# Hybrid gated convolution and gated linear attention block, prompt and samples

A Trainium2 kernel in raw Bass, and a series of changes to it. Each change is traced through the code, then its result is given.

The kernel normalises the token rows, transposes them on the tensor engine through `acc` into `act_y`, and then runs weight units through a loop over heads, with the 36 entries of `STEPS` per head. For each unit the sync queue loads weights into `raw[par]`, the scalar engine rounds them into `w_hi[par]`, the vector engine subtracts the remainder into `w_lo[par]`, and the tensor engine accumulates the product in `acc[par]`. The counters `raw_in`, `hi_ready`, `lo_ready` and `unit_done` order these stages, while `act_freed` and `dve_freed` report that a reader has finished with an accumulator. Unit 0 is the low-rank forget code, which is split into `w_hi[0]`, multiplied by `forget_code`, and summed in `lr_t` before the loop. The vector constants and the convolution state arrive over the pool queue, are turned through `bank`, and are copied into `cvec` and `conv_state`.

## The inputs

The reference program's inputs, by name, type and shape:

~~~text
x_prompt: float32 [1, 512, 2048]
x_sample: float32 [8, 8, 2048]
state_conv: float32 [1, 8, 2, 2048]
state_gla: float32 [1, 8, 4, 256, 512]
norm_g: float32 [1, 2048]
w_in: float32 [1, 2048, 18448]
conv_w: float32 [1, 3, 2048]
w_alpha2: float32 [1, 16, 1024]
b_alpha: float32 [1, 1024]
gla_norm_g: float32 [1, 512]
w_branch_a: float32 [1, 2048, 2048]
w_branch_b: float32 [1, 2048, 2048]
w_out: float32 [1, 2048, 2048]
final_norm_g: float32 [2048]
~~~

## The kernel

This version passes the check below. Parts that the changes do not touch are left out, as marked.

~~~python
from contextlib import ExitStack
import concourse.bass as bass
from concourse import mybir
ALU = mybir.AluOpType
ACT = mybir.ActivationFunctionType
AX_X = mybir.AxisListType.X
F32 = mybir.dt.float32
F32R = mybir.dt.float32r
U8 = mybir.dt.uint8
P = 128
EPS = 1e-6
TAU = 16.0
LEVELS = [64, 32, 16, 8, 4, 2, 1]
NLEVEL = len(LEVELS) + 1
STEPS = (["q"] * 2 + ["k"] * 2 + ["v"] * 4 + ["conv_c", "conv_x", "conv_b", "conv_g"] * 4
         + ["gla_gate"] * 4 + ["gate_a"] * 4 + ["gate_b"] * 4)
NSTEP = len(STEPS)
LAST_READER = {"q": "act", "k": "act", "v": "act", "conv_c": "act", "gate_a": "act", "gate_b": "act",
               "conv_x": "dve", "conv_b": "dve", "conv_g": "dve", "gla_gate": "dve"}
def hybrid_kernel(nc, x_prompt, x_sample, state_conv, state_gla, norm_g, w_in, conv_w, w_alpha2,
                  b_alpha, gla_norm_g, w_branch_a, w_branch_b, w_out, final_norm_g,
                  const_f32,
                  y_prompt, y_sample, new_conv_prompt, new_gla_prompt, new_conv_sample, new_gla_sample):
    D = x_prompt.shape[2]
    TP = x_prompt.shape[1]
    NS, LS = x_sample.shape[0], x_sample.shape[1]
    TS = NS * LS
    T = TP + TS
    H, DK, DV = state_gla.shape[2:]
    RANK = w_alpha2.shape[1]
    KT = D // P
    NT = TP // P
    KK, VV = DK // P, DV // P
    CH = KT // H
    UNIT = KT * P
    LR_LO = 32
    XA_STEP = 3
    SCALED_BY_DVE, SCALED_BY_ACT = (0, 1, 2), (3, 4)
    HALF = T // 2
    LAST = T - P
    S0 = P - TS
    NB = NT + NS
# ... lines 43 to 55 left out
    za_d = nc.dram_tensor("za_d", [KT, P, 2, T], F32R, kind="Internal").ap()
    zb_d = nc.dram_tensor("zb_d", [KT, P, 2, T], F32R, kind="Internal").ap()
    gate_d = nc.dram_tensor("gate_d", [2, KT, P, T], F32, kind="Internal").ap()
    ma_d = nc.dram_tensor("ma_d", [KT, P, T], F32, kind="Internal").ap()
    ctx = ExitStack()
    with ctx:
# ... lines 62 to 64 left out
        ctx.enter_context(nc.sbuf_tensor("arena", [P, arena_bytes // 4], F32))
        size = {F32: 4, F32R: 4, U8: 1}
        cursor = {"at": base}
        def put(name, shape, dt):
            t = nc.alloc_sbuf_tensor_at(name, shape, dt, offset=cursor["at"])
            n = size[dt]
            for s in shape[1:]:
                n *= s
            cursor["at"] += (n + 31) // 32 * 32
            return t
# ... lines 75 to 113 left out
        z_tile = put("z_tile", [P, 2, T], F32R)
        u_tile = put("u_tile", [P, TP + 2 + NS * (LS + 2)], F32)
        ssq = put("ssq", [P, P], F32)
        rstd = put("rstd", [P, P], F32)
        decay_end = put("decay_end", [P, KK, NB], F32)
        w2h = put("w2h", [LR_LO + RANK, DK], F32)
        conv_tail = put("conv_tail", [P, CH, 2 * NS + 2], F32)
        cursor["at"] = max(cursor["at"], staging_end)
        lr_t = put("lr_t", [P, T], F32)
        cvec = put("cvec", [P, 64], F32)
        conv_state = put("conv_state", [P, KT, 2 * NS], F32)
        masks = put("masks", [P, NLEVEL, P], U8)
# ... lines 126 to 129 left out
        acc = [ctx.enter_context(nc.psum_tensor(f"acc{n}", [P, 1024], F32)) for n in range(2)]
        bank = ctx.enter_context(nc.psum_tensor("bank", [P, 4, 512], F32))
        A0 = 512 - HALF
        cbal, cconv, cgla = 0, 8, 8 + 3 * KT
        NVEC = cgla + VV
        G4 = 4
        NXT = (NT + 1) * (KT // G4)
        S = {}
        def sem(name):
            S[name] = ctx.enter_context(nc.semaphore(name))
            return S[name]
        const_in, ident_in, g_in = sem("const_in"), sem("ident_in"), sem("g_in")
        x_in = [sem(f"x_in{n}") for n in range(NT + 1)]
        raw_in = [sem(f"raw_in{n}") for n in range(2)]
        lr_zero = sem("lr_zero")
        hi_ready, lo_ready, unit_done = sem("hi_ready"), sem("lo_ready"), sem("unit_done")
        act_freed, dve_freed = sem("act_freed"), sem("dve_freed")
        act_self, dve_self, passed = sem("act_self"), sem("dve_self"), sem("passed")
        sq_done, eps_set, rms_in, x_scaled, cst_t, cst_ready = (
            sem(n) for n in ("sq_done", "eps_set", "rms_in", "x_scaled", "cst_t", "cst_ready"))
        xt_done, h_hi, h_lo = sem("xt_done"), sem("h_hi"), sem("h_lo")
        lr_sum, w2_zero = sem("lr_sum"), sem("w2_zero")
        w2_in, logits, abs_done, neg_part, soft_part, cum_ready = (
            sem(n) for n in ("w2_in", "logits", "abs_done", "neg_part", "soft_part", "cum_ready"))
        eb_ready, qe_ready, kd_diff, kd_exp, kd_ready, kd_turned, kd_saved = (
            sem(n) for n in ("eb_ready", "qe_ready", "kd_diff", "kd_exp", "kd_ready", "kd_turned", "kd_saved"))
        lvl_diff, lvl_exp, lvl_ready, gram_done, lvl_merged = (
            sem(n) for n in ("lvl_diff", "lvl_exp", "lvl_ready", "gram_done", "lvl_merged"))
        v_turned, v_saved = sem("v_turned"), sem("v_saved")
        v2_hi, v2_ready = sem("v2_hi"), sem("v2_ready")
        seq_kd, seq_mm, seq_upd = sem("seq_kd"), sem("seq_mm"), sem("seq_upd")
        st_in = [sem(f"st_in{n}") for n in range(2)]
        st_out = [sem(f"st_out{n}") for n in range(2)]
        inter_saved, chunk_mm, chunk_sq, chunk_state, sp_out = (
            sem(n) for n in ("inter_saved", "chunk_mm", "chunk_sq", "chunk_state", "sp_out"))
        ssq_ready, mean_mm, reps_set, o_ready = sem("ssq_ready"), sem("mean_mm"), sem("reps_set"), sem("o_ready")
        cg_sig, z_f32, z_hi, z_out = (
            sem(n) for n in ("cg_sig", "z_f32", "z_hi", "z_out"))
        tail_ready, tail_turned, tail_saved, tail_out = (
            sem(n) for n in ("tail_ready", "tail_turned", "tail_saved", "tail_out"))
# ... lines 170 to 178 left out
        START = 1
        block = ctx.enter_context(nc.Block())
        U_BODY = 1
        U_A = U_BODY + H * NSTEP
        U_B = U_A + KT
        U_O = U_B + KT
        U_END = U_O + KT
        act_upto = [sum(LAST_READER.get(k) == "act" for k in STEPS[:s + 1]) for s in range(NSTEP)]
        dve_upto = [sum(LAST_READER.get(k) == "dve" for k in STEPS[:s + 1]) for s in range(NSTEP)]
        ACT_PER, DVE_PER = act_upto[-1], dve_upto[-1]
        ACT0 = 1
        def wait_turn(eng, s, value):
            eng.wait_ge(s, value)
            eng.sem_inc(passed, 1)
        def load_unit(sp, u, src, par):
            if not isinstance(u, int) or u >= 2:
                wait_turn(sp, lo_ready, u - 1 + START)
            k, c = src.shape[1], src.shape[2]
            sp.dma_start(raw[par][:, :].rearrange("p (k c) -> p k c", k=k), src).then_inc(raw_in[par], 16)
        def round_hi(act, u, par, turns):
            act.wait_ge(raw_in[par], 16 * turns)
            if not isinstance(u, int) or u >= 2:
                act.wait_ge(unit_done, u - 1 + START)
            nc.scalar.activation(w_hi[par][:, :], raw[par][:, :], ACT.Copy).then_inc(hi_ready, 1)
        def subtract_lo(dve, u, par):
            dve.wait_ge(hi_ready, u + 1)
            nc.vector.tensor_tensor(w_lo[par][:, :], raw[par][:, :], w_hi[par][:, :].bitcast(F32),
                                    ALU.subtract).then_inc(lo_ready, 1)
        PASSES = ((0, 0), (0, 1), (1, 0))
        def channel_unit(pe, u, par, x, last_tile=None):
            pe.wait_ge(lo_ready, u + 1 + START)
            out = acc[par]
            for k in range(KT):
# ... lines 212 to 220 left out
        def par_of(s):
            return (U_BODY + s) % 2
        def turns_of(i, u_lit, per):
            return (per // 2) * i + (u_lit // 2 + 1)
        @block.sync
        def _(sp):
            sp.dma_start(ident[:, :], const_f32[:, 0:P]).then_inc(ident_in, 16)
            sp.dma_start(x_rows[:, 0, :], x_prompt[0, 0:P, :]).then_inc(x_in[0], 16)
            sp.dma_start(g_rows[:, :], norm_g[0].partition_broadcast(P)).then_inc(g_in, 16)
# ... lines 230 to 232 left out
            sp.wait_ge(lr_zero, 1)
            sp.dma_start(raw[0][:, :].rearrange("p (k c) -> p k c", k=KT)[:, :, 0:RANK],
                         w_in_k[:, :, c_lr:c_lr + RANK]).then_inc(raw_in[0], 16)
            def step_src(i, s):
                kind = STEPS[s]
# ... lines 238 to 256 left out
                sp.wait_ge(y_dve, SCALED_BY_DVE.index(t) + 1)
                sp.dma_start(y_prompt[0, t * P:(t + 1) * P, :], resid[:, t, :]).then_inc(y_out_sp, 16)
            sp.wait_ge(y_out_sp, 16 * len(SCALED_BY_DVE))
        @block.gpsimd
        def _(pool):
            nc.gpsimd.memset(raw[0][:, :], 0.0).then_inc(lr_zero, 1)
            pool.dma_start(vec_rows[cbal:cbal + 8, :], b_alpha[0].rearrange("(k p) -> k p", p=P)).then_inc(const_in, 16)
            pool.dma_start(vec_rows[cconv:cconv + 3 * KT, :],
                           conv_w[0].rearrange("j (k p) -> (j k) p", p=P)).then_inc(const_in, 16)
            pool.dma_start(vec_rows[cgla:cgla + VV, :],
                           gla_norm_g[0].rearrange("(k p) -> k p", p=P)).then_inc(const_in, 16)
            pool.dma_start(conv_rows[:, :], state_conv[0].rearrange("s r d -> (s r) d")).then_inc(const_in, 16)
            pool.dma_start(reset[:, :], const_f32[:, P:P + T]).then_inc(const_in, 16)
            pool.dma_start(seq_sel[:, :], const_f32[:, P + T:P + T + NS]).then_inc(const_in, 16)
            mask_stage = mix_tile[:, :, :].rearrange("p a t -> p (a t)")[:, 0:NLEVEL * P]
            pool.dma_start(mask_stage, const_f32[:, P + T + NS:P + T + NS + NLEVEL * P]).then_inc(const_in, 16)
            pool.wait_ge(const_in, 16 * 7)
            pool.wait_ge(xt_done, NXT)
            pool.wait_ge(cst_ready, 1)
            nc.gpsimd.memset(w2h[:, :], 0.0).then_inc(w2_zero, 1)
            pool.wait_ge(w2_zero, 1)
            def head(i, last):
                for r0 in (0, LR_LO):
                    pool.dma_start(w2h[r0:r0 + RANK, :], w_alpha2[0, :, bass.ds(i * DK, DK)]).then_inc(w2_in, 16)
                def load_state(j):
                    if j >= 2:
                        wait_turn(pool, st_out[j % 2], i * (8 * NS) + 16 * (j // 2))
                    pool.dma_start(states[:, j % 2, :, :],
                                   state_gla[0, j, bass.ds(i, 1), :, :].rearrange("h (k p) v -> p (h k) v", p=P)
                                   ).then_inc(st_in[j % 2], 16)
                def wait_z(m):
                    step = STEPS.index("conv_g") + 4 * m if m < 4 else STEPS.index("gla_gate") + m - 4
                    wait_turn(pool, dve_freed, i * DVE_PER + dve_upto[step] + START)
                load_state(0)
                load_state(1)
                for j in range(NS):
                    wait_turn(pool, seq_upd, i * NS + (j + 1))
# ... lines 294 to 320 left out
                for n in range(8):
                    wait_turn(pool, act_freed, i * ACT_PER + (ACT0 + act_upto[STEPS.index("gate_a") + n]) + START)
                    pool.dma_start(gate_d[n // 4, bass.ds(i * CH + n % 4, 1)].rearrange("k p t -> p (k t)"),
                                   gate_tile[:, n % 2, :]).then_inc(gate_out[n % 2], 16)
# ... lines 325 to 357 left out
            def next_b(i, n):
                wait_turn(pool, mix_lo, i * 2 + (n + 1))
                pool.dma_start(mix_tile[:, n, :], ma_d[bass.ds(i * 2 + (n + 2), 1)].rearrange("k p t -> p (k t)")
                               ).then_inc(ma_in[n], 16)
                pool.dma_start(gate_tile[:, n, :], gate_d[1, bass.ds(i * 2 + (n + 2), 1)].rearrange("k p t -> p (k t)")
                               ).then_inc(gate_in[n], 16)
# ... lines 364 to 367 left out
            for t in range(NT):
                pool.dma_start(resid[:, t, :], x_prompt[0, t * P:(t + 1) * P, :]).then_inc(resid_in, 16)
            pool.dma_start(resid[0:S0, NT, :], x_prompt[0, LAST:TP, :]).then_inc(resid_in, 16)
            pool.dma_start(resid[S0:P, NT, :], xs_rows).then_inc(resid_in, 16)
            pool.dma_start(gfin[:, :], final_norm_g.partition_broadcast(P)).then_inc(resid_in, 16)
# ... lines 373 to 379 left out
        def queries(tokens, l):
            if l == len(LEVELS):
                return tokens
            B = LEVELS[l]
            return tokens.rearrange("p (c n) -> p c n", n=2 * B)[:, :, B:2 * B]
        def prompt_blocks(t, n):
            return t[:, :, 0:TP].rearrange("p k (c n) -> p k c n", n=n)
        def sample_blocks(t, n):
            return t[:, :, TP:T].rearrange("p k (c n) -> p k c n", n=n)
        def lr_parts(h):
            prompt = bank[:, 2:4, :].rearrange("p b (q h t) -> p (b q) h t", q=2, h=2)
            return prompt[:, :, h, :], bank[:, 0, h * TS:(h + 1) * TS]
        @block.scalar
        def _(act):
            A = nc.scalar.activation
            act.sem_inc(act_freed, START)
            def row_root(t):
                n = P if t < NT else TS
                act.wait_ge(x_in[t], 16)
                if t:
                    act.wait_ge(sq_done, t)
                A(w_lo[1][0:n, :], x_rows[0:n, t, :], ACT.Square,
                  accum_out=stat[0:n, t:t + 1]).then_inc(sq_done, 1)
                act.wait_ge(sq_done, t + 1)
                A(stat[0:n, 16 + t:17 + t], stat[0:n, t:t + 1], ACT.Sqrt, bias=eps[0:n, :], scale=1.0 / D
                  ).then_inc(rms_in, 1)
            act.wait_ge(eps_set, 1)
            row_root(0)
            row_root(1)
            for t in range(NT + 1):
                if t + 2 <= NT:
                    row_root(t + 2)
                if t == 1:
                    round_hi(act, 0, 0, 1)
                n = P if t < NT else TS
                for g in range(KT // G4):
                    act.wait_ge(xt_done, t * (KT // G4) + g + 1)
                    A(act_y[:, g * G4:(g + 1) * G4, 0, t * P:t * P + n],
                      acc[g // 2][:, g % 2 * 512:g % 2 * 512 + G4 * n].rearrange("p (k t) -> p k t", k=G4),
                      ACT.Copy).then_inc(h_hi, 1)
            round_hi(act, 1, 1, 1)
            act.wait_ge(unit_done, 1 + START)
            A(lr_t[:, 0:TP].rearrange("p (c t) -> p c t", c=NT), lr_parts(0)[0], ACT.Copy)
            A(lr_t[:, TP:T], lr_parts(0)[1], ACT.Copy).then_inc(act_freed, 1)
            with act.Fori(0, H) as i:
                for s, kind in enumerate(STEPS):
                    n = s - STEPS.index(kind)
                    u1 = i * NSTEP + (U_BODY + s + 1)
                    round_hi(act, u1, par_of(s + 1), turns_of(i, U_BODY + s + 1, NSTEP))
                    par = par_of(s)
                    out = acc[par][:, A0:A0 + T]
                    act.wait_ge(unit_done, i * NSTEP + (U_BODY + s + 1) + START)
                    if kind == "q":
                        A(qk[:, 0, n, :], out, ACT.Copy, scale=DK ** -0.5).then_inc(act_freed, 1)
                    if kind == "k":
                        A(qk[:, 1, n, :], out, ACT.Copy).then_inc(act_freed, 1)
                    if kind == "v":
                        if n < 2:
                            act.wait_ge(dve_freed, i * DVE_PER + START)
                        else:
                            act.wait_ge(v_turned, i * VV + (n - 1))
                        A(mix_tile[:, n % 2, :], out, ACT.Copy).then_inc(act_freed, 1)
                    if kind in ("conv_c", "conv_g", "gla_gate"):
                        act.wait_ge(dve_freed, i * DVE_PER + dve_upto[s - 1] + START)
                    if s == 8:
                        act.wait_ge(v_turned, i * VV + (VV - 1))
                    if kind == "conv_c":
                        A(mix_tile[:, 0, :], out, ACT.Copy).then_inc(act_freed, 1)
                    if kind == "conv_g":
                        A(mix_tile[:, 0, :], out, ACT.Sigmoid).then_inc(cg_sig, 1)
# ... lines 450 to 457 left out
                    if kind in ("gate_a", "gate_b"):
# ... lines 459 to 461 left out
                        else:
                            act.wait_ge(w2_in, i * 32 + 32)
                        A(gate_tile[:, m % 2, :], out, ACT.Sigmoid).then_inc(act_freed, 1)
                    if s == 1:
                        act.wait_ge(logits, i + 1)
# ... lines 467 to 490 left out
                    if 8 <= s < 8 + len(LEVELS):
                        l = s - 8
                        act.wait_ge(lvl_diff, i * len(LEVELS) + (l + 1))
                        for half, sign in ((0, -1), (1, 1)):
                            B = LEVELS[l]
# ... lines 496 to 534 left out
            def squares(m):
                act.wait_ge(out_sum, m + 1 + START)
                if not isinstance(m, int) or m >= 1:
                    act.wait_ge(squared, m)
                for t in range(NT + 1):
                    ins = A(mix_tile[:, :, :].rearrange("p a t -> p (a t)")[:, t * P:(t + 1) * P],
                            resid[:, t, bass.ds(m * P, P)], ACT.Square,
                            accum_out=parts[:, bass.ds(m * (NT + 1) + t, 1)])
                ins.then_inc(squared, 1)
            def out_tiles(i, first, last):
                for n in range(2):
                    u1 = U_O + n + 1
                    if not (last and n == 1):
                        round_hi(act, i * 2 + u1, u1 % 2, turns_of(i, u1, 2))
                    act.wait_ge(unit_done, i * 2 + u1 + START)
                    if not first:
                        act.wait_ge(out_turned, i * 2 + (n - 1))
                    A(gate_tile[:, n, :], acc[(U_O + n) % 2][:, A0:A0 + T], ACT.Copy).then_inc(act_freed, 1)
                    if not (first and n == 0):
                        squares(i * 2 + (n - 1))
# ... lines 555 to 563 left out
            for t in SCALED_BY_ACT:
                A(resid[:, t, :], resid[:, t, :], ACT.Copy, scale=stat[:, 24 + t:25 + t]).then_inc(y_act, 1)
        @block.tensor
        def _(pe):
            pe.sem_inc(unit_done, START)
            pe.wait_ge(ident_in, 16)
            def forget_code(t):
                n = P if t < NT else TS
                out = bank[:, 2 + t // 2, t % 2 * 256:t % 2 * 256 + 2 * n] if t < NT else bank[:, 0, 0:2 * n]
                for k in range(KT):
                    mm = nc.tensor.matmul(out, w_hi[0][:, k * P:(k + 1) * P],
                                          act_y[:, k, :, t * P:t * P + n], start=(k == 0), stop=(k == KT - 1))
                return mm
            for t in range(NT + 1):
                n = P if t < NT else TS
                pe.wait_ge(x_scaled, t + 1)
                for g in range(KT // G4):
                    if t:
                        pe.wait_ge(h_lo, (t - 1) * (KT // G4) + g + 1)
                    for k in range(G4):
                        o = g % 2 * 512 + k * n
                        tr = nc.tensor.transpose(acc[g // 2][:, o:o + n],
                                                 x_rows[0:n, t, (g * G4 + k) * P:(g * G4 + k + 1) * P],
                                                 ident[0:n, 0:n])
                    tr.then_inc(xt_done, 1)
                if t == 1:
                    pe.wait_ge(lo_ready, 1 + START)
                if t:
                    forget_code(t - 1)
            pe.wait_ge(const_in, 16 * 7)
            nc.tensor.transpose(bank[:, 1, 256:256 + NVEC], vec_rows[0:NVEC, :], ident[0:NVEC, 0:NVEC])
            for k in range(KT):
                tr = nc.tensor.transpose(bank[:, 1, k * 2 * NS:(k + 1) * 2 * NS], conv_rows[:, k * P:(k + 1) * P],
                                         ident[0:2 * NS, 0:2 * NS])
            tr.then_inc(cst_t, 1)
            pe.wait_ge(h_lo, NXT)
            forget_code(NT).then_inc(unit_done, 1)
            with pe.Fori(0, H) as i:
                for s, kind in enumerate(STEPS):
                    u, par = i * NSTEP + (U_BODY + s), par_of(s)
                    n = s - STEPS.index(kind)
                    if s >= 2:
                        k2, back = s - 2, 0
                    else:
                        k2, back = s - 2 + NSTEP, 1
                    if LAST_READER[STEPS[k2]] == "act":
                        pe.wait_ge(act_freed, i * ACT_PER + (ACT0 + act_upto[k2] - back * ACT_PER) + START)
                    else:
                        pe.wait_ge(dve_freed, i * DVE_PER + (dve_upto[k2] - back * DVE_PER) + START)
                    channel_unit(pe, u, par, act_y)
                    if s == 1:
                        pe.wait_ge(w2_in, i * 32 + 32)
                        pe.wait_ge(lr_sum, 1)
                        for kk in range(KK):
                            ap = bank[:, 2 * kk:2 * kk + 2, :].rearrange("p b c -> p (b c)")
                            for j in range(2):
                                mm = nc.tensor.matmul(ap[:, A0 + j * HALF:A0 + (j + 1) * HALF],
                                                      w2h[:, kk * P:(kk + 1) * P],
                                                      lr_t[0:LR_LO + RANK, j * HALF:(j + 1) * HALF], start=True, stop=True)
                        mm.then_inc(logits, 1)
                    if 5 <= s <= 8:
                        m = s - 5
                        pe.wait_ge(act_freed, i * ACT_PER + (ACT0 + act_upto[s - 1]) + START)
                        if m == 0:
                            pe.wait_ge(kd_saved, i + 1)
                        if m >= 2:
                            pe.wait_ge(v_saved, i * VV + (m - 1))
                        for c in range(NT + 1):
                            t0 = c * P if c < NT else LAST
                            b, o = 2 * (m % 2) + c // 4, c % 4 * P
                            tr = nc.tensor.transpose(bank[:, b, o:o + P], mix_tile[:, m % 2, t0:t0 + P], ident[:, :])
                        tr.then_inc(v_turned, 1)
                    if s == 4:
# ... lines 637 to 727 left out
            with pe.Fori(0, KT // 2) as i:
                for n in range(2):
                    pe.wait_ge(act_freed, ACT0 + H * ACT_PER + START)
                    if n == 0:
                        pe.wait_ge(dve_freed, i * 2 + (H * DVE_PER - 1) + START)
# ... lines 733 to 740 left out
            def turn_out(m, n, unordered):
                pe.wait_ge(act_freed, m + (ACT0 + H * ACT_PER + 1) + START)
                if unordered:
                    pe.wait_ge(out_sum, m - 1 + START)
                for c in range(NT + 1):
                    t0 = c * P if c < NT else LAST
                    b, o = 2 * n + c // 4, c % 4 * P
                    tr = nc.tensor.transpose(bank[:, b, o:o + P], gate_tile[:, n, t0:t0 + P], ident[:, :])
                tr.then_inc(out_turned, 1)
            def out_tiles(i, first):
                for n in range(2):
                    u = i * 2 + (U_O + n)
                    if first:
                        pe.wait_ge(dve_freed, H * DVE_PER + 2 * KT - 1 + n + START)
                        channel_unit(pe, u, (U_O + n) % 2, act_x, (mix_lo, KT))
                    else:
                        pe.wait_ge(act_freed, i * 2 + (ACT0 + H * ACT_PER + n - 1) + START)
                        channel_unit(pe, u, (U_O + n) % 2, act_x)
                    if not (first and n == 0):
                        turn_out(i * 2 + (n - 1), 1 - n, not first)
# ... lines 761 to 765 left out
        def _(dve):
            V = nc.vector
            for sm in (lo_ready, dve_freed, out_sum):
                dve.sem_inc(sm, START)
            V.memset(eps[:, :], EPS).then_inc(eps_set, 1)
            count = [0]
            base = [0]
            def link(ins):
                count[0] += 1
                ins.then_inc(dve_self, 1)
                dve.wait_ge(dve_self, base[0] + count[0])
            def refined(root, ms, eps_ap, one, two):
                link(V.reciprocal(one, root))
                if eps_ap is None:
                    link(V.tensor_tensor(two, ms, one, ALU.mult))
                else:
                    link(V.scalar_tensor_tensor(out=two, in0=ms, scalar=eps_ap, in1=one, op0=ALU.add, op1=ALU.mult))
                link(V.tensor_tensor(two, two, one, ALU.mult))
                link(V.tensor_scalar(two, two, -0.5, 1.5, ALU.mult, ALU.add))
                link(V.tensor_tensor(one, one, two, ALU.mult))
            V.memset(mean_w[:, :], 1.0 / DV)
            def scale_rows(t):
                n = P if t < NT else TS
                dve.wait_ge(rms_in, t + 1)
                link(V.tensor_scalar(stat[0:n, 8 + t:9 + t], stat[0:n, t:t + 1], 1.0 / D, EPS, ALU.mult, ALU.add))
                refined(stat[0:n, 16 + t:17 + t], stat[0:n, 8 + t:9 + t], None, stat[0:n, 24 + t:25 + t],
                        stat[0:n, 32 + t:33 + t])
                if t == 0:
                    dve.wait_ge(g_in, 16)
                V.scalar_tensor_tensor(out=x_rows[0:n, t, :], in0=x_rows[0:n, t, :], scalar=stat[0:n, 24 + t:25 + t],
                                       in1=g_rows[0:n, :], op0=ALU.mult, op1=ALU.mult).then_inc(x_scaled, 1)
            scale_rows(0)
            for t in range(NT + 1):
                if t < NT:
                    scale_rows(t + 1)
                n = P if t < NT else TS
                for g in range(KT // G4):
                    dve.wait_ge(h_hi, t * (KT // G4) + g + 1)
                    hk = act_y[:, g * G4:(g + 1) * G4, :, t * P:t * P + n]
                    V.tensor_tensor(hk[:, :, 1, :],
                                    acc[g // 2][:, g % 2 * 512:g % 2 * 512 + G4 * n].rearrange("p (k t) -> p k t", k=G4),
                                    hk[:, :, 0, :].bitcast(F32), ALU.subtract).then_inc(h_lo, 1)
                if t == 0:
                    dve.wait_ge(hi_ready, 1)
                    lr_w = w_hi[0][:, :].rearrange("p (k c) -> p k c", k=KT)
                    V.tensor_tensor(lr_w[:, :, LR_LO:LR_LO + RANK],
                                    raw[0][:, :].rearrange("p (k c) -> p k c", k=KT)[:, :, 0:RANK],
                                    lr_w[:, :, 0:RANK].bitcast(F32), ALU.subtract).then_inc(lo_ready, 1)
            subtract_lo(dve, 1, 1)
            dve.wait_ge(const_in, 16 * 7)
            V.tensor_copy(masks[:, :, :].rearrange("p l t -> p (l t)"),
                          mix_tile[:, :, :].rearrange("p a t -> p (a t)")[:, 0:NLEVEL * P])
            dve.wait_ge(cst_t, 1)
            V.tensor_copy(cvec[:, 0:NVEC], bank[:, 1, 256:256 + NVEC])
            V.tensor_copy(conv_state[:, :, :].rearrange("p k r -> p (k r)"), bank[:, 1, 0:KT * 2 * NS]
                          ).then_inc(cst_ready, 1)
            SELF0 = count[0]
            dve.wait_ge(act_freed, ACT0 + START)
            lr_p, lr_s = lr_t[:, 0:TP].rearrange("p (c t) -> p c t", c=NT), lr_t[:, TP:T]
            V.tensor_tensor(lr_p, lr_p, lr_parts(1)[0], ALU.add)
            V.tensor_tensor(lr_s, lr_s, lr_parts(1)[1], ALU.add).then_inc(lr_sum, 1)
            SELF_PER = 56
            with dve.Fori(0, H) as i:
                count[0] = 0
                base[0] = i * SELF_PER + SELF0
                def level_diff(l):
                    B = LEVELS[l]
                    ins = None
                    for view, ok in ((prompt_blocks, True), (sample_blocks, 2 * B <= LS)):
                        if ok:
                            c = view(cum, 2 * B)
                            for kk in range(KK):
                                ref = c[:, kk, :, B - 1:B].to_broadcast(list(c[:, kk].shape))
                                ins = V.tensor_tensor(view(dec, 2 * B)[:, kk], c[:, kk], ref, ALU.subtract)
                    ins.then_inc(lvl_diff, 1)
                def level_mult(l):
                    B = LEVELS[l]
                    tt = T if 2 * B <= LS else TP
                    dve.wait_ge(lvl_exp, i * len(LEVELS) + (l + 1))
                    for half, src in ((0, 1), (1, 0)):
                        for kk in range(KK):
                            a = dec[:, kk, 0:tt].rearrange("p (c n) -> p c n", n=2 * B)[:, :, half * B:(half + 1) * B]
                            b = qk[:, src, kk, 0:tt].rearrange("p (c n) -> p c n", n=2 * B)[:, :, half * B:(half + 1) * B]
                            ins = V.tensor_tensor(a, a, b, ALU.mult)
                    ins.then_inc(lvl_ready, 1)
                for s, kind in enumerate(STEPS):
                    n = s - STEPS.index(kind)
                    par = par_of(s)
                    out = acc[par][:, A0:A0 + T]
                    subtract_lo(dve, i * NSTEP + (U_BODY + s + 1), par_of(s + 1))
                    if 5 <= s <= 8:
                        m = s - 5
# ... lines 858 to 862 left out
                    if kind == "conv_x":
                        c = n // 4
                        if c == 0:
                            V.memset(u_tile[:, 0:2], 0.0)
                        us = u_tile[:, TP + 2:].rearrange("p (s l) -> p s l", s=NS)
                        V.tensor_copy(us[:, :, 0:2], conv_state[:, bass.ds(i * CH + c, 1), :]
                                      .rearrange("p k (s r) -> p (k s) r", r=2))
                        dve.wait_ge(act_freed, i * ACT_PER + (ACT0 + act_upto[s - 1]) + START)
                        dve.wait_ge(unit_done, i * NSTEP + (U_BODY + s + 1) + START)
                        V.tensor_tensor(u_tile[:, 2:TP + 2], mix_tile[:, 0, 0:TP], out[:, 0:TP], ALU.mult)
                        link(V.tensor_tensor(us[:, :, 2:], mix_tile[:, 0, TP:T].rearrange("p (s l) -> p s l", s=NS),
                                             out[:, TP:T].rearrange("p (s l) -> p s l", s=NS), ALU.mult))
# ... lines 875 to 909 left out
                    if kind in ("conv_g", "gla_gate"):
                        dve.wait_ge(z_hi, i * 8 + (m + 1))
                        V.tensor_tensor(z_tile[:, 1, :], mix_tile[:, 1, :], z_tile[:, 0, :].bitcast(F32),
                                        ALU.subtract).then_inc(dve_freed, 1)
                    if s == 1:
                        dve.wait_ge(abs_done, i + 1)
# ... lines 916 to 929 left out
                    if s == 3:
# ... lines 931 to 937 left out
                        dve.wait_ge(kd_exp, i + 1)
                        dve.wait_ge(act_freed, i * ACT_PER + ACT0 + 4 + START)
                        V.tensor_tensor(dec[:, :, :], dec[:, :, :], qk[:, 1, :, :], ALU.mult).then_inc(kd_ready, 1)
                    if s == 8:
# ... lines 942 to 978 left out
                    if 8 <= s <= 15:
# ... lines 980 to 984 left out
                        V.scalar_tensor_tensor(out=kd_seq[0:TS, j % 2, :], in0=kd_rows[S0:P, NT, :],
                                               scalar=seq_sel[S0:P, j:j + 1],
                                               in1=kd_seq[S0:P, j % 2, :].bitcast(F32),
                                               op0=ALU.mult, op1=ALU.subtract).then_inc(seq_kd, 1)
                    if 17 <= s <= 17 + NT:
                        c = s - 17
# ... lines 991 to 1011 left out
                        if c:
# ... lines 1013 to 1018 left out
                            ins.then_inc(o_ready, 1)
                        V.tensor_reduce(ssq[:, 0:w], sq.rearrange("p v t -> p t v"), AX_X, ALU.add).then_inc(ssq_ready, 1)
                    if s == 18 + NT:
                        dve.wait_ge(reps_set, i * (NT + 1) + (NT + 1))
# ... lines 1023 to 1038 left out
            with dve.Fori(0, KT // 2) as i:
                for n in range(2):
# ... lines 1041 to 1047 left out
                    dve.wait_ge(dve_freed, i * 2 + (H * DVE_PER + KT + n + 1) + START)
                    V.tensor_tensor(g, g, mix_tile[:, n, :], ALU.add).then_inc(mix_sum, 1)
                    dve.wait_ge(mix_hi, i * 2 + (n + 1))
                    xk = act_x[:, bass.ds(i * 2 + n, 1), :, :].rearrange("p k h t -> p (k h) t")
                    V.tensor_tensor(xk[:, 1, :], g, xk[:, 0, :].bitcast(F32), ALU.subtract).then_inc(mix_lo, 1)
            def add_turned(m, n):
                dve.wait_ge(out_turned, m + 1)
                two = bank[:, 2 * n:2 * n + 2, :].rearrange("p b c -> p (b c)")
                dst = resid[:, :, bass.ds(m * P, P)]
                V.tensor_tensor(dst, dst, two[:, 0:(NT + 1) * P].rearrange("p (t c) -> p t c", c=P), ALU.add
                                ).then_inc(out_sum, 1)
            def weight(m):
                dve.wait_ge(squared, m + 1)
                dst = resid[:, :, bass.ds(m * P, P)]
                g = gfin[:, bass.ds(m * P, P)].rearrange("p (o c) -> p o c", o=1).to_broadcast([P, NT + 1, P])
                V.tensor_tensor(dst, dst, g, ALU.mult).then_inc(weighted, 1)
            def out_tiles(i, first, last):
                for n in range(2):
                    u1 = U_O + n + 1
                    if not (last and n == 1):
                        subtract_lo(dve, i * 2 + u1, u1 % 2)
                    if first and n == 1:
                        dve.wait_ge(resid_in, 16 * (NT + 3))
                    if not (first and n == 0):
                        add_turned(i * 2 + (n - 1), 1 - n)
                    if not first:
                        weight(i * 2 + (n - 2))
# ... lines 1075 to 1094 left out
_INS = ["x_prompt", "x_sample", "state_conv", "state_gla", "norm_g", "w_in", "conv_w", "w_alpha2", "b_alpha",
# ... lines 1096 to 1110 left out
def kernel(**inputs):
# ... lines 1112 to 1117 left out
    for name in _INS:
        a = _np.ascontiguousarray(inputs[name])
        arrays[f"in_{name}"] = a
        args.append(nc.dram_tensor(f"in_{name}", a.shape, _mybir.dt.from_np(a.dtype), kind="ExternalInput").ap())
# ... lines 1122 to 1125 left out
    args.append(nc.dram_tensor("in_const_f32", a.shape, _mybir.dt.float32, kind="ExternalInput").ap())
# ... lines 1127 to 1129 left out
    for n, shape in enumerate(outs):
        args.append(nc.dram_tensor(f"out_{n}", shape, _mybir.dt.float32, kind="ExternalOutput").ap())
# ... lines 1132 to 1135 left out
~~~

## The check

Each version is built for the chip and then run in the instruction-level simulator with its race detector on. The run must end, and the outputs must be finite and agree with the reference within bounds. A version can fail by a data race (a PSUM bank conflict among them), a semaphore race, a deadlock, NaN or inf, wrong values, a read of memory that it has not written, or a refusal by the build. The simulator fills memory that was never written with NaN and refuses most reads of bytes that still belong to an earlier tile.

## Change 1, to the kernel above

This one passes the check and is taken as given; some later changes start from it.

~~~diff
--- before.py
+++ after.py
@@ -145,8 +145,8 @@
         hi_ready, lo_ready, unit_done = sem("hi_ready"), sem("lo_ready"), sem("unit_done")
         act_freed, dve_freed = sem("act_freed"), sem("dve_freed")
         act_self, dve_self, passed = sem("act_self"), sem("dve_self"), sem("passed")
-        sq_done, eps_set, rms_in, x_scaled, cst_t, cst_ready = (
-            sem(n) for n in ("sq_done", "eps_set", "rms_in", "x_scaled", "cst_t", "cst_ready"))
+        sq_done, eps_set, rms_in, x_scaled, vec_t, vec_ready, cst_t, cst_ready = (
+            sem(n) for n in ("sq_done", "eps_set", "rms_in", "x_scaled", "vec_t", "vec_ready", "cst_t", "cst_ready"))
         xt_done, h_hi, h_lo = sem("xt_done"), sem("h_hi"), sem("h_lo")
         lr_sum, w2_zero = sem("lr_sum"), sem("w2_zero")
         w2_in, logits, abs_done, neg_part, soft_part, cum_ready = (
~~~

## Change 2, on top of change 1

~~~diff
--- before.py
+++ after.py
@@ -148,7 +148,7 @@
         sq_done, eps_set, rms_in, x_scaled, vec_t, vec_ready, cst_t, cst_ready = (
             sem(n) for n in ("sq_done", "eps_set", "rms_in", "x_scaled", "vec_t", "vec_ready", "cst_t", "cst_ready"))
         xt_done, h_hi, h_lo = sem("xt_done"), sem("h_hi"), sem("h_lo")
-        lr_sum, w2_zero = sem("lr_sum"), sem("w2_zero")
+        lr_split, lr_sum, w2_zero = sem("lr_split"), sem("lr_sum"), sem("w2_zero")
         w2_in, logits, abs_done, neg_part, soft_part, cum_ready = (
             sem(n) for n in ("w2_in", "logits", "abs_done", "neg_part", "soft_part", "cum_ready"))
         eb_ready, qe_ready, kd_diff, kd_exp, kd_ready, kd_turned, kd_saved = (
@@ -272,6 +272,7 @@
             pool.dma_start(mask_stage, const_f32[:, P + T + NS:P + T + NS + NLEVEL * P]).then_inc(const_in, 16)
             pool.wait_ge(const_in, 16 * 7)
             pool.wait_ge(xt_done, NXT)
+            pool.wait_ge(vec_ready, 1)
             pool.wait_ge(cst_ready, 1)
             nc.gpsimd.memset(w2h[:, :], 0.0).then_inc(w2_zero, 1)
             pool.wait_ge(w2_zero, 1)
@@ -587,11 +588,11 @@
                                                  ident[0:n, 0:n])
                     tr.then_inc(xt_done, 1)
                 if t == 1:
-                    pe.wait_ge(lo_ready, 1 + START)
+                    pe.wait_ge(lr_split, 1)
                 if t:
                     forget_code(t - 1)
             pe.wait_ge(const_in, 16 * 7)
-            nc.tensor.transpose(bank[:, 1, 256:256 + NVEC], vec_rows[0:NVEC, :], ident[0:NVEC, 0:NVEC])
+            nc.tensor.transpose(bank[:, 0, 256:256 + NVEC], vec_rows[0:NVEC, :], ident[0:NVEC, 0:NVEC]).then_inc(vec_t, 1)
             for k in range(KT):
                 tr = nc.tensor.transpose(bank[:, 1, k * 2 * NS:(k + 1) * 2 * NS], conv_rows[:, k * P:(k + 1) * P],
                                          ident[0:2 * NS, 0:2 * NS])
@@ -810,20 +811,19 @@
                     lr_w = w_hi[0][:, :].rearrange("p (k c) -> p k c", k=KT)
                     V.tensor_tensor(lr_w[:, :, LR_LO:LR_LO + RANK],
                                     raw[0][:, :].rearrange("p (k c) -> p k c", k=KT)[:, :, 0:RANK],
-                                    lr_w[:, :, 0:RANK].bitcast(F32), ALU.subtract).then_inc(lo_ready, 1)
+                                    lr_w[:, :, 0:RANK].bitcast(F32), ALU.subtract).then_inc(lr_split, 1)
+                    dve.sem_inc(lo_ready, 1)
             subtract_lo(dve, 1, 1)
             dve.wait_ge(const_in, 16 * 7)
             V.tensor_copy(masks[:, :, :].rearrange("p l t -> p (l t)"),
                           mix_tile[:, :, :].rearrange("p a t -> p (a t)")[:, 0:NLEVEL * P])
+            dve.wait_ge(vec_t, 1)
+            V.tensor_copy(cvec[:, 0:NVEC], bank[:, 0, 0:NVEC]).then_inc(vec_ready, 1)
             dve.wait_ge(cst_t, 1)
-            V.tensor_copy(cvec[:, 0:NVEC], bank[:, 1, 256:256 + NVEC])
             V.tensor_copy(conv_state[:, :, :].rearrange("p k r -> p (k r)"), bank[:, 1, 0:KT * 2 * NS]
                           ).then_inc(cst_ready, 1)
             SELF0 = count[0]
-            dve.wait_ge(act_freed, ACT0 + START)
-            lr_p, lr_s = lr_t[:, 0:TP].rearrange("p (c t) -> p c t", c=NT), lr_t[:, TP:T]
-            V.tensor_tensor(lr_p, lr_p, lr_parts(1)[0], ALU.add)
-            V.tensor_tensor(lr_s, lr_s, lr_parts(1)[1], ALU.add).then_inc(lr_sum, 1)
+            subtract_lo(dve, 1, 1)
             SELF_PER = 56
             with dve.Fori(0, H) as i:
                 count[0] = 0
~~~

The change adds `lr_split`, gives the `cvec` transpose and copy their own semaphores and moves them to index 0 of `bank`, and puts a second `subtract_lo(dve, 1, 1)` where the `lr_t` additions stood. Two things are to be checked: whether the `cvec` copy reads the columns of `bank` that the `vec_rows` transpose wrote, and whether `lr_sum` reaches the value awaited before the logits matmuls, with `lr_t` holding its complete sum.

The `vec_rows` transpose writes `bank[:, 0, 256:256 + NVEC]`, while the copy into `cvec` reads `bank[:, 0, 0:NVEC]`, columns that belong to `forget_code(NT)`. The columns do not match. The only printed increment of `lr_sum` stood on the removed addition, so `pe.wait_ge(lr_sum, 1)` has no signal and `lr_t` lacks its second part. Both are faults, but both lie behind the tensor engine's transposes for `t` = 2, which wait for `h_lo` signals of the vector engine's pass `t` = 1.

The vector engine's pass `t == 0` comes before that. Its subtraction reads `raw[0]` and now signals `lr_split`; a separate `dve.sem_inc(lo_ready, 1)` takes `lo_ready` from `START` = 1 to 2. In `load_unit`, unit 2 waits for `u - 1 + START` = 2 and then overwrites `raw[0]` by DMA.

The Trainium skill's page "PSUM — Partial Sum Buffer" states that a sequencer increment waits only for dispatch of earlier instructions, not for their completion. The load is therefore released while the subtraction can still be reading `raw[0]`, and nothing else orders the two.

Verdict: it fails with a data race.

Result: the version failed with a data race.

~~~text
RaceCondition: Single-core race (core 0)
WRITE(raw0_49) without proper synchronization with prior op READ(raw0_49) which is DVE instruction #21, but this WRITE is only synchronized with DVE instructions through #15. The current op is SDMA packets on HWDGE queue of SP (qSPDynamicHW) engines 0,1,2,3,4,5,6,7,8,9,10,11,12,13,14,15 (#9 on engine 0).
Prior Instruction I-7233 : DVE TensorTensor wait:S[hi_ready]>=1 out=[dt.float32r@w_hi0_51_set+32:[[2048, 128], [128, 16], [1, 16]]] in=[dt.float32@raw0_49_set:[[2048, 128], [128, 16], [1, 16]], dt.float32@w_hi0_51_set:[[2048, 128], [128, 16], [1, 16]]] op=AluOpType.subtract  update:S[lr_split]++1
[cut]
~~~

## Change 3, on top of change 1

~~~diff
--- before.py
+++ after.py
@@ -272,6 +272,7 @@
             pool.dma_start(mask_stage, const_f32[:, P + T + NS:P + T + NS + NLEVEL * P]).then_inc(const_in, 16)
             pool.wait_ge(const_in, 16 * 7)
             pool.wait_ge(xt_done, NXT)
+            pool.wait_ge(vec_ready, 1)
             pool.wait_ge(cst_ready, 1)
             nc.gpsimd.memset(w2h[:, :], 0.0).then_inc(w2_zero, 1)
             pool.wait_ge(w2_zero, 1)
@@ -591,7 +592,7 @@
                 if t:
                     forget_code(t - 1)
             pe.wait_ge(const_in, 16 * 7)
-            nc.tensor.transpose(bank[:, 1, 256:256 + NVEC], vec_rows[0:NVEC, :], ident[0:NVEC, 0:NVEC])
+            nc.tensor.transpose(bank[:, 1, 256:256 + NVEC], vec_rows[0:NVEC, :], ident[0:NVEC, 0:NVEC]).then_inc(vec_t, 1)
             for k in range(KT):
                 tr = nc.tensor.transpose(bank[:, 1, k * 2 * NS:(k + 1) * 2 * NS], conv_rows[:, k * P:(k + 1) * P],
                                          ident[0:2 * NS, 0:2 * NS])
@@ -815,8 +816,9 @@
             dve.wait_ge(const_in, 16 * 7)
             V.tensor_copy(masks[:, :, :].rearrange("p l t -> p (l t)"),
                           mix_tile[:, :, :].rearrange("p a t -> p (a t)")[:, 0:NLEVEL * P])
+            dve.wait_ge(vec_t, 1)
+            V.tensor_copy(cvec[:, 0:NVEC], bank[:, 1, 256:256 + NVEC]).then_inc(vec_ready, 1)
             dve.wait_ge(cst_t, 1)
-            V.tensor_copy(cvec[:, 0:NVEC], bank[:, 1, 256:256 + NVEC])
             V.tensor_copy(conv_state[:, :, :].rearrange("p k r -> p (k r)"), bank[:, 1, 0:KT * 2 * NS]
                           ).then_inc(cst_ready, 1)
             SELF0 = count[0]
~~~

The change signals `vec_t` from the `vec_rows` transpose, lets the `cvec` copy start on it instead of on `cst_t`, and makes the pool queue wait for `vec_ready`. Two things are to be checked: whether the `cvec` copy and the `conv_rows` transposes never access `bank[:, 1]` at the same time, and whether `vec_ready` and `cst_ready` both reach 1 before the memset of `w2h`.

The `vec_rows` transpose writes `bank[:, 1, 256:256 + NVEC]` and raises `vec_t` to 1. The tensor engine then goes straight on, with no wait, to `KT` transposes of `conv_rows` into `bank[:, 1, k * 2 * NS:(k + 1) * 2 * NS]`; only the last of them raises `cst_t`. The copy into `cvec` now follows `dve.wait_ge(vec_t, 1)`, and `dve.wait_ge(cst_t, 1)` stands after it.

So the vector engine may read index 1 of `bank` while the tensor engine writes it. The columns are disjoint, yet both sides use one 2 KiB bank over the same partitions. The Trainium skill's page "PSUM — Partial Sum Buffer" says that such a pair collides even at disjoint columns, that the hardware does not arbitrate, and that the read can return wrong data. In the version it starts from, the copy stood behind `cst_t`, after the last transpose.

At the second place, the `cvec` copy gives `vec_ready` one increment and the `conv_state` copy gives `cst_ready` one. The pool queue waits for 1 of each before the memset of `w2h`, so that place holds. The unordered access to `bank[:, 1]` remains.

Verdict: it fails with a data race.

Result: the version failed with a data race.

~~~text
PsumBankConflict: PSUM bank conflict (core 0): DVE READ(bank) and the earlier PE WRITE(bank) both use PSUM bank 5, partitions 0-31, and nothing orders them: the earlier instruction is PE instruction #161 and engine DVE is only synchronized with PE instructions through #145. Two engines may not access one 2048-byte PSUM bank within the same 32-partition quadrant at the same time, reads included and whether or not their bytes overlap (here partitions 0-127 on PE and 0-127 on DVE): the bank is one single-ported RAM per partition and the hardware does not arbitrate. On trn2 the NEFF runs to completion and NRT reports TRAINIUM_NC_ERROR_TYPE_PSUM_COLLISION (NRT_EXEC_COMPLETED_WITH_ERR, code 1004), a colliding read can return corrupted data and a colliding Activation or DVE write is mostly dropped; measured for every pairing of a PE write, an Activation read or write and a DVE read or write in one block, clean across quadrants and across banks. Order the two with a semaphore wait, or put them on different banks. (neuron-cc's scheduler fences such pairs, in a pass concourse does not run; Tile serializes the accesses to each PSUM bank.)
[cut]
~~~

## Change 4, to the kernel above

~~~diff
--- before.py
+++ after.py
@@ -406,11 +406,10 @@
             act.wait_ge(eps_set, 1)
             row_root(0)
             row_root(1)
+            round_hi(act, 0, 0, 1)
             for t in range(NT + 1):
                 if t + 2 <= NT:
                     row_root(t + 2)
-                if t == 1:
-                    round_hi(act, 0, 0, 1)
                 n = P if t < NT else TS
                 for g in range(KT // G4):
                     act.wait_ge(xt_done, t * (KT // G4) + g + 1)
~~~

The change moves `round_hi(act, 0, 0, 1)` from the second pass of the scalar engine's transpose loop to just before that loop. Two things are to be checked: whether `raw_in[0]` reaches 16 without needing anything the scalar engine issues after that wait, and whether no other access to the bytes of `w_hi[0]` is outstanding when the activation writes them at its new place.

`round_hi(act, 0, 0, 1)` waits for `raw_in[0]` at 16 × 1. That count comes from the sync queue's load of `w_in_k` into `raw[0]`, whose printed wait is `sp.wait_ge(lr_zero, 1)`. The increment of `lr_zero` sits on the memset of `raw[0]`, the first instruction of the pool queue, with no wait before it. Neither needs the scalar engine. `row_root(0)` and `row_root(1)` are already issued, so `scale_rows(0)` and `scale_rows(1)` have their `rms_in` counts of 1 and 2. The wait closes no circle.

The activation writes `w_hi[0]`. Because `u` is 0, `round_hi` skips its `unit_done` wait. It needs none, because no printed instruction before it reads or writes `w_hi[0]`. The two `row_root` calls before it write `w_lo[1]` and `stat`. The first reader, the vector engine's split of `lr_w`, waits for `hi_ready` 1; `forget_code(0)` follows `pe.wait_ge(lo_ready, 1 + START)`, which that split signals. The scalar engine's next write, for unit 2, is still issued inside the head loop, behind a wait for `unit_done` at 2, which `forget_code(NT)` signals. `hi_ready` still receives unit 0 first and unit 1 second, so every later count keeps its meaning.

Verdict: it passes the check.

Result: the version passed the check.
